# A change to a kernel

A Trainium2 kernel in raw Bass. Each change is traced through the code before it is run; then its result is given, and at the end why.

## The inputs

From the reference program:

~~~python
D_MODEL = 1024
BATCH = 1
SEQ = 1024
DEPTH = 1
DEC_BATCH = 8
DEC_SEQ = 16
PAST_LEN = 1024
CHUNK = 64
Q_BLOCK = 2 * CHUNK
N_HEADS = 16
HEAD_DIM = D_MODEL // N_HEADS
ATT_W = N_HEADS * HEAD_DIM
D_RNN = D_MODEL
RNN_BLOCKS = 16
RNN_BW = D_RNN // RNN_BLOCKS
CONV_W = 4
RG_C = 8.0
D_FF = ((8 * D_MODEL // 3 + 255) // 256) * 256
N_BRANCH = 2
N_MOD = 9
MACARON_W = 0.5
EPS = 1e-6
FGT_BIAS_INIT = 3.0
IN_COLS = 2 * D_RNN + 3 * ATT_W + N_HEADS + N_BRANCH * D_MODEL
IN_SPLITS = (D_RNN, 2 * D_RNN, 2 * D_RNN + ATT_W, 2 * D_RNN + 2 * ATT_W, 2 * D_RNN + 3 * ATT_W, 2 * D_RNN + 3 * ATT_W + N_HEADS, 2 * D_RNN + 3 * ATT_W + N_HEADS + D_MODEL)
kernel_name = 'hybrid_rglru_fox_macaron_stream_step'
~~~

The reference program's inputs, by name, type and shape:

~~~text
x_prompt: float32 [1, 1024, 1024]
x_sample: float32 [8, 16, 1024]
cache_k: float32 [1, 8, 1024, 16, 64]
cache_v: float32 [1, 8, 1024, 16, 64]
cache_logf: float32 [1, 8, 1024, 16]
state_conv: float32 [1, 8, 3, 1024]
state_rglru: float32 [1, 8, 1024]
c_prompt: float32 [1, 1024]
c_sample: float32 [8, 1024]
w_ada: float32 [1, 1024, 9216]
b_ada: float32 [1, 9216]
ffn1_norm: float32 [1, 1024]
ffn1_w1: float32 [1, 1024, 2816]
ffn1_w3: float32 [1, 1024, 2816]
ffn1_w2: float32 [1, 2816, 1024]
mix_norm: float32 [1, 1024]
w_in: float32 [1, 1024, 7184]
b_fgt: float32 [1, 16]
conv_w: float32 [1, 4, 1024]
conv_b: float32 [1, 1024]
rg_wa: float32 [1, 16, 64, 64]
rg_ba: float32 [1, 1024]
rg_wx: float32 [1, 16, 64, 64]
rg_bx: float32 [1, 1024]
rg_lam: float32 [1, 1024]
w_br_rnn: float32 [1, 1024, 1024]
w_br_att: float32 [1, 1024, 1024]
w_out: float32 [1, 1024, 1024]
ffn2_norm: float32 [1, 1024]
ffn2_w1: float32 [1, 1024, 2816]
ffn2_w3: float32 [1, 1024, 2816]
ffn2_w2: float32 [1, 2816, 1024]
final_norm: float32 [1024]
w_ada_f: float32 [1024, 2048]
b_ada_f: float32 [2048]
~~~

## The kernel

This version passes the check below. Parts that the changes do not touch are left out, as marked.

~~~python
import numpy as np
from contextlib import ExitStack
import concourse.bass as bass
from concourse import mybir
F32 = mybir.dt.float32
F32R = mybir.dt.float32r
ALU = mybir.AluOpType
ACT = mybir.ActivationFunctionType
D = 1024
TP, SB, ST = 1024, 8, 16
TS = SB * ST
T = TP + TS
PAST = 1024
H, HD = 16, 64
KT = D // 128
CH = 384
# ... lines 17 to 33 left out
def program(nc, ctx, a, o):
    def sb(stack, name, shape, dt=F32):
        return stack.enter_context(nc.sbuf_tensor(name, shape, dt))
    S = {}
# ... lines 38 to 54 left out
    def sem(name):
        name, _ = LATER.get(name, (name, 0))
        if name not in S:
            S[name] = ctx.enter_context(nc.semaphore(name))
        return S[name]
    psum = ctx.enter_context(nc.psum_tensor("psum", [128, 8 * 512], F32))
    ps = [psum[:, 512 * n:512 * n + 512] for n in range(8)]
# ... lines 62 to 183 left out
    NEWK = PAST // 128
# ... lines 185 to 223 left out
    ou = [sb(patf, f"ou{n}", [128, TP]) for n in range(2)]
# ... lines 225 to 229 left out
    before = 16 * TP + 2 * 8 * HD + 3 * 16 + 128
# ... lines 231 to 282 left out
    def mm3(eng, out, whi, wlo, ahi, alo, first, last, opens=None):
# ... lines 284 to 286 left out
        eng.matmul(out, whi, alo, start=False, stop=False)
        return eng.matmul(out, wlo, ahi, start=False, stop=last)
# ... lines 289 to 376 left out
    def setup_scalar(eng):
        eng.sem_inc(sem("proj_free"), 6)
        eng.sem_inc(sem("tok_moved"), 2)
        eng.sem_inc(sem("ri_moved"), 2)
        for n in range(2):
            eng.sem_inc(sem(f"tok_stored{n}"), 16)
            eng.sem_inc(sem(f"st_stored{n}"), 16)
            eng.sem_inc(sem(f"a_stored{n}"), 16)
# ... lines 385 to 414 left out
    def setup_gpsimd(eng):
        eng.sem_inc(sem("w_lo_done"), CREDIT)
# ... lines 417 to 420 left out
        eng.affine_select(out=ident[:], in_=ident[:], compare_op=ALU.not_equal, fill=1.0, base=0,
                          pattern=[[-1, 128]], channel_multiplier=1).then_inc(sem("const"), 1)
# ... lines 423 to 425 left out
        eng.affine_select(out=mask_f[:], in_=mask_f[:], compare_op=ALU.is_ge, fill=MASKED, base=0,
                          pattern=[[-1, 128]], channel_multiplier=1).then_inc(sem("const"), 1)
# ... lines 428 to 433 left out
        eng.affine_select(out=mask_f[0:ST, :].rearrange("p (h q) -> p h q", q=ST),
                          in_=mask_f[0:ST, :].rearrange("p (h q) -> p h q", q=ST), compare_op=ALU.not_equal,
                          fill=1.0, base=0, pattern=[[0, 8], [-1, ST]], channel_multiplier=1).then_inc(sem("const"), 1)
# ... lines 437 to 449 left out
    def setup_tensor(eng):
        eng.sem_inc(sem("w_used"), CREDIT - 1)
        eng.sem_inc(sem("x_turned"), CREDIT)
        eng.sem_inc(sem("pa_s"), 16)
# ... lines 454 to 522 left out
    def setup_vector(eng):
        eng.sem_inc(sem("x_moved"), CREDIT)
        eng.sem_inc(sem("y_free"), CREDIT)
# ... lines 526 to 602 left out
        eng.activation(stats(n, c), stats(n, c), ACT.Sqrt, scale=1.0 / D, bias=eps_col[:]).then_inc(sem("rms_ready"), 1)
# ... lines 604 to 662 left out
        bank = ps[STAT_BANKS[n][c]][:, CH // parts * part:CH // parts * (part + 1)]
        last = eng.reciprocal(bank, bank)
# ... lines 665 to 748 left out
    def wait_product(eng, f, p, w, j, s, first=False):
# ... lines 750 to 755 left out
    def wait_taken(eng, f, p, w, j, s, first=False):
# ... lines 757 to 767 left out
    def wait_step(eng, f, p, w, name, s, first=False):
# ... lines 769 to 790 left out
    def left_sum(eng, f, p, w, j, first=False):
# ... lines 792 to 800 left out
    def left_hi(eng, f, p, w, j, first=False):
# ... lines 802 to 849 left out
    def up_tensor(eng, f):
        def plain(n):
# ... lines 852 to 861 left out
            for which, bank in ((0, 2 * (n % 2)), (1, 2 * (n % 2) + 1)):
# ... lines 863 to 865 left out
                for k in range(KT):
                    opens = sem("w_used") if (n, which, k) == (0, 0, 0) else None
                    done = mm3(eng, ps[bank][:, 0:CH], whi[k], wlo[k], acts_hi[:, k, tokens_of(c)],
                               acts_lo[:, k, tokens_of(c)], k == 0, k == KT - 1, opens)
                if (n, which) == (5, 0):
                    done.then_inc(sem("w_used"), 1)
                if f == 1 and (n, which) == (0, 0):
                    norm_sum(eng, 2, 2)
            done.then_inc(sem("a_full"), 1)
        def product(p, w, j, s, first=False):
# ... lines 876 to 941 left out
        def keep(p, w, j, s, first=False):
# ... lines 943 to 946 left out
        def gate(p, j, s, first=False):
# ... lines 948 to 985 left out
        keep(0, 0, M1, 0, first=True)
        left_hi(eng, f, 0, 0, A22, first=True)
        keep(0, 0, M5, 0, first=True)
        gate(0, M2, 0, first=True)
        right_split_hi(eng, f, 1, T1)
        right_split_hi(eng, f, 1, T3)
        gate(0, M7, 0, first=True)
        right_split_hi(eng, f, 1, T2)
        right_split_hi(eng, f, 1, T4)
        gate(0, M3, 0, first=True)
        gate(0, M4, 0, first=True)
        keep(0, 0, M1, 1, first=True)
        left_hi(eng, f, 0, 1, A11)
        gate(0, M2, 1, first=True)
        left_hi(eng, f, 0, 1, A12)
        keep(0, 0, M5, 1, first=True)
        left_hi(eng, f, 0, 1, S1)
        left_hi(eng, f, 0, 1, S2)
        gate(0, M7, 1, first=True)
        left_hi(eng, f, 0, 1, S3)
        gate(0, M3, 1, first=True)
        left_hi(eng, f, 0, 1, S4)
        gate(0, M4, 1, first=True)
# ... lines 1009 to 1039 left out
        def out(p, w, j, s, other, first=False):
# ... lines 1041 to 1051 left out
        def c11(p, w, s, first=False):
# ... lines 1053 to 1055 left out
        def sum_u(p, w, s, first=False):
            wait_product(eng, f, p, w, M6, s, first)
            eng.tensor_tensor(m1[s][:], product_in(M6, s, first), m1[s][:], ALU.add).then_inc(sem("up_moved"), 1)
        def sum_v(p, w, s, first=False):
# ... lines 1060 to 1062 left out
        def sum_w(p, w, s, first=False):
            wait_product(eng, f, p, w, M7, s, first)
            eng.tensor_tensor(m1[s][:], product_in(M7, s, first), m1[s][:], ALU.add).then_inc(sem("up_step"), 1)
        def c22(p, w, s, first=False):
            wait_step(eng, f, p, w, "V", s, first)
            out(p, w, M7, s, m5[s][:], first)
        def c12(p, w, s, first=False):
            wait_product(eng, f, p, w, M3, s, first)
            out(p, w, M3, s, m5[s][:], first)
        def c21(p, w, s, first=False):
# ... lines 1073 to 1128 left out
        left_sum(eng, f, 0, 0, S1, first=True)
        left_sum(eng, f, 0, 0, S2, first=True)
# ... lines 1131 to 1138 left out
        left_sum(eng, f, 0, 0, S3, first=True)
        left_sum(eng, f, 0, 0, S4, first=True)
        right_split_lo(eng, f, 0, T4)
        c11(0, 0, 0, first=True)
        right_sum(eng, f, 1, T3)
        right_sum(eng, f, 1, T1)
        sum_u(0, 0, 0, first=True)
        right_sum(eng, f, 1, T2)
        sum_v(0, 0, 0, first=True)
        sum_w(0, 0, 0, first=True)
        c22(0, 0, 0, first=True)
        right_sum(eng, f, 1, T4)
        c12(0, 0, 0, first=True)
        right_split_lo(eng, f, 1, T1)
        c21(0, 0, 0, first=True)
        right_split_lo(eng, f, 1, T2)
        c11(0, 0, 1, first=True)
        left_sum(eng, f, 0, 1, S1)
        sum_u(0, 0, 1, first=True)
        sum_v(0, 0, 1, first=True)
        left_sum(eng, f, 0, 1, S2)
        sum_w(0, 0, 1, first=True)
        c22(0, 0, 1, first=True)
        left_sum(eng, f, 0, 1, S3)
        c12(0, 0, 1, first=True)
        left_sum(eng, f, 0, 1, S4)
        c21(0, 0, 1, first=True)
# ... lines 1166 to 1265 left out
    def load_down(eng, f, i, raw, p=None):
# ... lines 1267 to 1635 left out
    def add_gated(eng, bank, xt, d, c, gate, done, step):
# ... lines 1637 to 1642 left out
        last = eng.scalar_tensor_tensor(xt[:, d, t0:t0 + cp], bank[:, 0:cp], mods[:, gate, d, 0:1],
                                        xt[:, d, t0:t0 + cp], ALU.mult, ALU.add)
# ... lines 1645 to 1648 left out
        last.then_inc(sem(done), 1)
# ... lines 1650 to 1799 left out
        def body(i, first, last=False):
# ... lines 1801 to 1904 left out
    class Steps:
        def __init__(self, eng, name, base):
            self.eng, self.sem, self.base, self.n = eng, sem(name), base, 0
        def done(self, instruction):
# ... lines 1909 to 1913 left out
    def proj_vector(eng):
        eng.sem_inc(sem("rnn_done"), 2)
# ... lines 1916 to 1929 left out
        def body(i, first):
# ... lines 1931 to 1933 left out
            for t in range(2):
# ... lines 1935 to 1937 left out
                s.done(eng.memset(xpad[t][:, 0:PAD], 0.0))
# ... lines 1939 to 1941 left out
                s.done(eng.tensor_copy(xs_[:, :, 0:PAD], cs[:, :, :, ds(tile, 1)].rearrange("p s j n -> p s (j n)")))
                s.settle()
                for j in range(CONV_W):
                    w = channel(G_CONVW + KT * j, t)
                    for out, src in ((xc[t][:, 0:TP], xpad[t][:, j:j + TP]), (out_s, xs_[:, :, j:j + ST])):
                        if j == 0:
                            s.done(eng.tensor_scalar(out, src, w, channel(G_CONVB, t), ALU.mult, ALU.add))
                        else:
                            s.done(eng.scalar_tensor_tensor(out, src, w, out, ALU.mult, ALU.add))
# ... lines 1951 to 1956 left out
            for t in range(2):
# ... lines 1958 to 1960 left out
                s.done(eng.tensor_tensor(it[t][:], it[t][:], xc[t][:], ALU.mult))
                s.settle()
                s.done(eng.tensor_scalar(xc[t][:], rt[t][:], 1.0, None, ALU.add))
                s.settle()
                s.done(eng.reciprocal(xc[t][:], xc[t][:]))
                s.done(eng.tensor_scalar(rt[t][:], rt[t][:], -1.0, 1.0, ALU.mult, ALU.add))
                s.settle()
                s.done(eng.tensor_tensor(root, root, xc[t][:], ALU.mult))
                s.done(eng.tensor_tensor(rt[t][:], rt[t][:], xc[t][:], ALU.mult))
                s.settle()
                s.done(eng.tensor_tensor(it[t][:], it[t][:], root, ALU.mult))
                first_a, first_u = rt[t][:, TP:T:ST], it[t][:, TP:T:ST]
                s.done(eng.tensor_tensor(tmp8[t][:], first_a, h0[:].rearrange("p (s n) -> p s n", s=SB)[:, :, ds(tile, 1)].rearrange("p s n -> p (s n)"), ALU.mult))
                s.settle()
                s.done(eng.tensor_tensor(first_u, first_u, tmp8[t][:], ALU.add))
                s.done(eng.memset(first_a, 0.0))
                s.settle()
                s.done(eng.tensor_tensor_scan(xc[t][:], rt[t][:], it[t][:], 0.0, ALU.mult, ALU.add))
# ... lines 1979 to 1988 left out
    SLOTS = 12
# ... lines 1990 to 2070 left out
    def mix_tensor(eng):
# ... lines 2072 to 2106 left out
        def turn_probs(v, blocks):
            eng.wait_ge(sem("sa_exp"), v + 1)
            for kb in blocks:
                n = 128 if kb < NEWK else ST
                last = eng.transpose(psum[0:n, base + 128 * kb:base + 128 * kb + 128], sp[:, 128 * kb:128 * kb + n], ident[:])
            last.then_inc(sem("sa_pt"), 1)
        def weighted(v):
# ... lines 2114 to 2117 left out
            for kb in range(NEWK + 1):
                for p in range(4):
                    probs, val = ((spT[:, kb, 32 * p:32 * p + 32], vc[:, kb, 128 * p:128 * p + 128]) if kb < NEWK else
                                  (spT[0:ST, kb, 32 * p:32 * p + 32], vn[:, 128 * p:128 * p + 128]))
                    last = eng.matmul(psum[32 * p:32 * p + 32, base + 1280:base + 1408], probs, val,
                                      start=(kb == 0), stop=(kb == NEWK), skip_group_check=True)
# ... lines 2124 to 2127 left out
        def piece(i, s, first, last):
            u, b, g, at = unit_of(i, s)
            keys = s < WINDOWS * SLOTS
            done = not (first and s < SLOTS)
# ... lines 2132 to 2135 left out
            if done and at == 4:
                turn_probs(u - 1, (0, 1, 2, 3, 8))
            if done and at == 5:
# ... lines 2139 to 2143 left out
            if done and at == 7:
                weighted(u - 1)
            if done and at == 9:
# ... lines 2147 to 2152 left out
        def body(i, first=False, last=False):
# ... lines 2154 to 2175 left out
        body(0, first=True)
# ... lines 2177 to 2179 left out
    def mix_scalar(eng):
        def piece(i, s, first, last):
            u, b, g, at = unit_of(i, s)
            keys = s < WINDOWS * SLOTS
            done = not (first and s < SLOTS)
# ... lines 2185 to 2190 left out
            if done and at == 1:
# ... lines 2192 to 2194 left out
            if done and at == 4:
# ... lines 2196 to 2199 left out
            if done and at == 5:
# ... lines 2201 to 2203 left out
        def body(i, first=False, last=False):
# ... lines 2205 to 2226 left out
        body(0, first=True)
# ... lines 2228 to 2242 left out
        def body(i, first=False):
# ... lines 2244 to 2256 left out
        body(0, first=True)
        with eng.Fori(1, N_IT) as i:
            body(i)
    def mix_vector(eng):
# ... lines 2261 to 2264 left out
        def piece(i, s, first, last):
            u, b, g, at = unit_of(i, s)
            keys = s < WINDOWS * SLOTS
            done = not (first and s < SLOTS)
# ... lines 2269 to 2275 left out
            if done and at == 4:
# ... lines 2277 to 2281 left out
            if done and at == 8:
# ... lines 2283 to 2288 left out
            if done and at == 10:
                output(i, s // SLOTS - 1, u)
# ... lines 2291 to 2297 left out
        def output(i, w, u):
            b, g = i * 2 + w // 2, w % 2
            eng.wait_ge(sem("sa_o_turned"), u)
            out = psum[:, base + 1408:base + 1536].rearrange("p (k n) -> p k n", k=4)
            for half in range(2):
                rows = slice(64 * half, 64 * half + 64)
                last = eng.tensor_copy(att_s[rows, 4 * g:4 * g + 4, ds(b * ST, ST)], out[rows, :, ST * half:ST * half + ST])
            last.then_inc(sem("sa_out"), 1)
        def body(i, first=False, last=False):
# ... lines 2307 to 2310 left out
        body(0, first=True)
# ... lines 2312 to 2332 left out
            if j == 1:
                eng.wait_ge(sem("a_lo"), NC)
                head_loads(eng, 0, 0)
                head_bias(eng, 0, 0)
                head_values(eng, 0, 0)
            if j == 2:
                merge_loads_ahead(eng)
            for t in range(2):
                out(j, t)
                if j < 3:
                    gate_in(j + 1, t)
        eng.wait_ge(sem("state_out_ready"), 2)
        cp = o["conv_prompt"][0, 0]
        cs = o["conv_sample"][0].rearrange("s j d -> (s j) d")
        for dst, r0, r1 in ((cp, 0, 3), (cs, 3, 27), (o["rglru_prompt"][0], 27, 28), (o["rglru_sample"][0], 28, 36)):
            eng.dma_start(dst, state_out[r0:r1, :]).then_inc(sem("states_stored"), 16)
        eng.dma_start(shift_dram, state_out[64:64 + NSEQ, :]).then_inc(sem("states_stored"), 16)
    def brr_tensor(eng):
        for j in range(4):
            for n in range(6):
                t, c = n // 3, n % 3
                q = 6 * j + n
                if j == 0:
                    if n < 4:
                        eng.wait_ge(sem("proj_free"), G_BRR - 4 + n + 1 + 6)
                    if t == 0:
                        eng.wait_ge(sem("a_lo"), c + 1)
                else:
                    eng.wait_ge(sem("br_free"), q - 6 + 1)
                if n == 0:
                    wait_block(eng, B_BRR + j)
                whi, wlo = wcols(PAIR_SLOTS[j % 2][2], t)
                for k in range(KT):
                    last = mm3(eng, ps[n][:, 0:CH], whi[k], wlo[k], acts_hi[:, k, tokens_of(c)],
                               acts_lo[:, k, tokens_of(c)], k == 0, k == KT - 1,
                               sem("w_used") if (n, k) == (0, 0) else None)
                last.then_inc(sem("br_full"), 1)
            if j == 1:
                eng.wait_ge(sem("states_ready"), 2 * N_IT)
                eng.wait_ge(sem("sa_out"), UNITS)
                mods_ready(eng, 3)
                for half in range(2):
                    for k in range(4):
                        eng.transpose(ps[6 + half][0:36, 128 * k:128 * k + 128], states[:, 4 * half + k, :], ident[:])
                        last = eng.matmul(ps[6 + half][64:64 + NSEQ, 128 * k:128 * k + 128],
                                          mods[:, NORM_MODS[3][0], 4 * half + k, :], ident[:], start=True, stop=True)
                last.then_inc(sem("state_rows_turned"), 1)
    def brr_scalar(eng):
        for j in range(1, 4):
            split_hi(eng, B_BRR + j, PAIR_SLOTS[j % 2], BRR_RAWS[j % 2] + j // 2)
        eng.wait_ge(sem("state_rows_turned"), 1)
        for half in range(2):
            cols_ = slice(512 * half, 512 * half + 512)
            eng.activation(state_out[0:36, cols_], ps[6 + half][0:36, :], ACT.Copy)
            eng.activation(state_out[64:64 + NSEQ, cols_], ps[6 + half][64:64 + NSEQ, :],
                           ACT.Copy).then_inc(sem("state_out_ready"), 1)
    def brr_gpsimd(eng):
        for j in range(1, 4):
            split_lo(eng, B_BRR + j, PAIR_SLOTS[j % 2])
    def brr_vector(eng):
        for c in range(NC):
            eng.wait_ge(sem("a_hi"), c + 1)
            eng.tensor_tensor(acts_lo[:, :, tokens_of(c)], a_stage[c][:],
                              acts_hi[:, :, tokens_of(c)].bitcast(F32), ALU.subtract).then_inc(sem("a_lo"), 1)
        for j in range(4):
            for n in range(6):
                t, c = n // 3, n % 3
                eng.wait_ge(sem("br_full"), 6 * j + n + 1)
                if c == 0:
                    eng.wait_ge(sem(f"gate_loaded{t}"), 16 * (j + 1))
                eng.tensor_tensor(st[t][:, tokens_of(c)], ps[n][:, 0:CH], st[t][:, tokens_of(c)], ALU.mult).then_inc(sem("br_free"), 1)
    PAIRS = H // 2
    STEPS = 16
    QUARTERS = 8
    UNITS_BEFORE = (0, 1, 2, 3, 4, 6, 8, 10)
    HEAD_UNITS = 12
    vs_ = [v[:].rearrange("p (k n) -> p k n", n=128) for v in vs]
    pT_hi = [w[:].rearrange("p (k n) -> p k n", n=256) for w in w_hi[0:2]]
    pT_lo = [w[:].rearrange("p (k n) -> p k n", n=256) for w in w_lo[0:2]]
    def units_of(i, k):
# ... lines 2413 to 2419 stand in the diff
        v_rows = o["v_prompt"][0, 0].rearrange("(m p) h d -> p m (h d)", p=128)
        eng.dma_start(vh[hh][:], v_rows[:, :, ds(hd * 64, 64)]).then_inc(sem(f"vh_loaded{hh}"), 16)
    def head_loads(eng, i, ahead):
        for half in range(2):
            rows = slice(64 * half, 64 * half + 64)
            eng.dma_start(kf[rows, :], k_dram[ds(i * 128 + ahead * 64, 64), 0:TP]).then_inc(sem("kq_loaded"), 16)
            eng.dma_start(qf[rows, :], q_dram[ds(i * 128 + ahead * 64, 64), 0:TP]).then_inc(sem("kq_loaded"), 16)
    def att_sync(eng):
        for t in range(2):
            eng.wait_ge(sem(f"z1_stored{t}"), 64)
        eng.wait_ge(sem("states_stored"), 80)
        def keys_values(i, hh, ahead):
            hd = i * 2 + hh + ahead
            eng.wait_ge(sem("pa_split"), hd - 1 + 2)
            head_loads(eng, i, hh + ahead)
            if ahead == 2:
                eng.wait_ge(sem("v_split"), 2 * hd - 2)
            head_values(eng, hd, (hh + ahead) % 2)
        def store_inverse(i, hh):
            hd = i * 2 + hh
            eng.wait_ge(sem("rec_moved"), hd + 1)
            eng.dma_start(rec_dram[ds(hd, 1), :].rearrange("o (q p) -> q (o p)", p=128), rec_rows[:]).then_inc(sem("rec_stored"), 16)
        def load_inverse(i, hh):
            hd = i * 2 + hh
            rows = slice(64 * hh, 64 * hh + 64)
            eng.wait_ge(sem("a_lo"), NC + 1)
            eng.wait_ge(sem("pair_scaled"), i + 1)
            eng.wait_ge(sem("rec_stored"), hd * 16 + 16 + 32)
            eng.dma_start(rb[rows, :], rec_dram[ds(hd, 1), :].to_broadcast([64, TP])).then_inc(sem("rb_loaded"), 16)
        def move_low(i, hh):
            rows = slice(64 * hh, 64 * hh + 64)
            other = slice(64 - 64 * hh, 128 - 64 * hh)
            eng.wait_ge(sem("pair_split"), i + 1)
            eng.wait_ge(sem("pa_o"), i * 8 + 4 * hh + 4 + 2)
            eng.dma_start(lw[rows, :], ou[hh][other, :]).then_inc(sem(f"lw_loaded{hh}"), 16)
        def body(i, first=False, last=False):
            for hh in range(2):
                hd = i * 2 + hh
                if first and hh == 0:
                    keys_values(i, 0, 1)
                if not (last and hh == 1):
                    eng.wait_ge(sem("pa_max"), i * 16 + 8 * hh + 16)
                    head_bias(eng, hd + 1, 1 - hh)
                prev = (i if hh else i - 1, 1 - hh)
                if not (first and hh == 0):
                    store_inverse(*prev)
                    move_low(*prev)
                    load_inverse(*prev)
                if not last:
                    keys_values(i, hh, 2)
        body(0, first=True)
        with eng.Fori(1, PAIRS - 1) as i:
            body(i)
        body(PAIRS - 1, last=True)
        store_inverse(PAIRS - 1, 1)
        move_low(PAIRS - 1, 1)
        load_inverse(PAIRS - 1, 1)
    def att_tensor(eng):
        def scores(i, k):
            hh, qi = k // 8, k % 8
            keys = 128 * (qi + 1)
            if qi == 0:
                eng.wait_ge(sem("pa_split"), i * 2 + hh + 2)
            eng.wait_ge(sem("pa_max"), i * 16 + k - 2 + 1 + 16)
            lhs = q_hl[hh][:, 128 * qi:128 * qi + 128]
            for c0 in range(0, keys, 512):
                c1 = min(c0 + 512, keys)
                out = psum[:, 1024 * (k % 2) + c0:1024 * (k % 2) + c1]
                eng.matmul(out, lhs, k_hi[hh][:, c0:c1], start=True, stop=False)
                last = eng.matmul(out, lhs, k_lo[hh][:, c0:c1], start=False, stop=c1 < keys)
            last = eng.matmul(psum[:, 1024 * (k % 2) + keys - 128:1024 * (k % 2) + keys], ident_r[:], causal_r[:],
                              start=False, stop=True)
            last.then_inc(sem("pa_s"), 1)
# ... lines 2493 to 2499 stand in the diff
                for kb in range(k0, k1):
                    last = eng.transpose(ps[bank_of(k, n)][:, 128 * (kb - k0):128 * (kb - k0) + 128],
                                         pr[k % 4][:, 128 * kb:128 * kb + 128], ident[:])
                last.then_inc(sem("pa_t"), 1)
        def values(i, q, low):
            j, hh = q % 4, q // 4
            done = i * 2 * HEAD_UNITS + (HEAD_UNITS * hh + (UNITS_BEFORE + (HEAD_UNITS,))[2 * j + 2])
            if not low:
                if j == 0:
                    eng.wait_ge(sem("v_split"), i * 4 + 2 * hh + 2)
# ... lines 2510 to 2521 stand in the diff
            for k in range(STEPS):
                if k + 2 < STEPS:
                    scores(i, k + 2)
                elif not last:
                    scores(i + 1, k + 2 - STEPS)
                turn(i, k, first)
                if k >= 2:
                    values(i, (k - 2) // 2, k % 2 == 1)
                elif not first:
                    values(i - 1, QUARTERS - 1, k == 1)
        eng.wait_ge(sem("br_free"), 20)
        scores(0, 0)
        eng.wait_ge(sem("br_free"), 22)
        scores(0, 1)
        eng.wait_ge(sem("br_free"), 24)
        eng.wait_ge(sem("state_out_ready"), 2)
        body(0, first=True)
        with eng.Fori(1, PAIRS - 1) as i:
            body(i)
        body(PAIRS - 1, last=True)
# ... lines 2542 to 2548 stand in the diff
        eng.wait_ge(sem("pa_s"), hd * 8 + 8)
        eng.activation(k_hi[hh][:], kf[:], ACT.Copy)
        eng.activation(q_hl[hh][:], qf[:], ACT.Copy).then_inc(sem("pa_hi"), 1)
    def att_scalar(eng):
        eng.wait_ge(sem("br_full"), 24)
        eng.activation(acts_hi[:, :, TP:T], att_s[:], ACT.Copy).then_inc(sem("a_hi"), 1)
        def exp(i, k):
            hh, qi = k // 8, k % 8
            keys = 128 * (qi + 1)
            if qi == 0:
                eng.wait_ge(sem("pa_rec"), i * 2 + hh - 1 + 2)
            eng.wait_ge(sem("pa_max"), i * 16 + k + 1 + 16)
            eng.activation(pr[k % 4][:, 0:keys], pr[k % 4][:, 0:keys], ACT.Exp, bias=stat[:, k % 4, 0:1], scale=-1.0,
                           accum_out=ssum[:, hh, qi:qi + 1]).then_inc(sem("pa_exp"), 1)
        def body(i, first=False, last=False):
            if first:
                exp(i, 0)
            for k in range(STEPS):
                if k + 1 < STEPS:
                    exp(i, k + 1)
                elif not last:
                    exp(i + 1, 0)
                hh, qi = k // 8, k % 8
                q = k // 2
                for n, (e, k0, k1) in enumerate(units_of(i, k)):
                    eng.wait_ge(sem("pa_t"), e + 1)
                    if not (first and q < 2):
                        eng.wait_ge(sem("pa_vh"), i * 8 + q - 1)
                    eng.activation(pT_hi[q % 2][:, k0:k1, 128 * (qi % 2):128 * (qi % 2) + 128],
                                   ps[bank_of(k, n)][:, 0:128 * (k1 - k0)].rearrange("p (k n) -> p k n", n=128),
                                   ACT.Copy).then_inc(sem("pa_h"), 1)
                if k == 1:
                    split_head_hi(eng, i, i * 2 + 1, 1)
                if k == 9 and not last:
                    split_head_hi(eng, i, i * 2 + 2, 0)
                if k == 13 and last:
                    eng.wait_ge(sem("v_split"), 4 * PAIRS)
                    eng.wait_ge(sem("pa_s"), 16 * PAIRS + 16)
                    split_hi(eng, B_BRA, BRA_FIRST_SLOT, BRA_RAWS[0])
        body(0, first=True)
        with eng.Fori(1, PAIRS - 1) as i:
            body(i)
        body(PAIRS - 1, last=True)
        last = PAIRS - 1
        eng.wait_ge(sem("pair_scaled"), PAIRS + 1)
        eng.activation(acts_hi[:, last, 0:TP], lw[:], ACT.Copy).then_inc(sem("pair_hi"), 1)
    def split_head_lo(eng, hd, hh):
        eng.wait_ge(sem("pa_hi"), hd + 1)
        eng.tensor_tensor(k_lo[hh][:], kf[:], k_hi[hh][:].bitcast(F32), ALU.subtract).then_inc(sem("pa_k_lo"), 1)
        eng.wait_ge(sem("pa_k_lo"), hd + 1)
        low = slice(64, 128)
        eng.tensor_tensor(q_hl[hh][low, :], qf[low, :], q_hl[hh][low, :].bitcast(F32), ALU.subtract).then_inc(sem("pa_split"), 1)
        eng.wait_ge(sem("pa_split"), hd + 2)
    def split_values(eng, i, hd, hh, first=False):
        main, rest = slice(64 * hh, 64 * hh + 64), slice(64 - 64 * hh, 128 - 64 * hh)
        eng.wait_ge(sem(f"vh_loaded{hh}"), i * 16 + 16)
        if not first:
            eng.wait_ge(sem("pa_vl"), hd * 4 - 4)
        eng.tensor_tensor(vs_[hh][:, :, main], vh[hh][:], ones[:, 0:HD].unsqueeze(1).to_broadcast([128, TP // 128, HD]), ALU.mult).then_inc(sem("v_split"), 1)
        eng.wait_ge(sem("v_split"), 2 * hd + 1)
        eng.tensor_tensor(vs_[hh][:, :, rest], vh[hh][:], vs_[hh][:, :, main].bitcast(F32), ALU.subtract).then_inc(sem("v_split"), 1)
    def add_low(eng, i, hh):
        hd = i * 2 + hh
        rows = slice(64 * hh, 64 * hh + 64)
        eng.wait_ge(sem(f"lw_loaded{hh}"), i * 16 + 16)
        return eng.tensor_tensor(lw[rows, :], ou[hh][rows, :], lw[rows, :], ALU.add).then_inc(sem("pair_added"), 1)
    def scale_pair(eng, i):
        eng.wait_ge(sem("pair_added"), i * 2 + 2)
        eng.wait_ge(sem("rb_loaded"), i * 32 + 32)
        eng.tensor_tensor(lw[:], lw[:], rb[:], ALU.mult).then_inc(sem("pair_scaled"), 1)
        eng.wait_ge(sem("pair_scaled"), i + 2)
    def att_gpsimd(eng):
        eng.sem_inc(sem("pair_scaled"), 1)
        eng.sem_inc(sem("pair_split"), 1)
        eng.sem_inc(sem("pa_split"), 1)
        split_head_lo(eng, 0, 0)
        split_values(eng, 0, 0, 0, first=True)
        eng.wait_ge(sem("a_hi"), NC + 1)
        eng.wait_ge(sem("v_split"), 2)
        eng.tensor_tensor(acts_lo[:, :, TP:T], att_s[:], acts_hi[:, :, TP:T].bitcast(F32), ALU.subtract).then_inc(sem("a_lo"), 1)
        def pair(i):
            scale_pair(eng, i)
            hi = acts_hi[:, ds(i, 1), 0:TP].rearrange("p o t -> p (o t)")
            lo = acts_lo[:, ds(i, 1), 0:TP].rearrange("p o t -> p (o t)")
            eng.tensor_copy(hi, lw[:]).then_inc(sem("pair_hi"), 1)
            eng.wait_ge(sem("pair_hi"), i + 1)
            eng.tensor_tensor(lo, lw[:], hi.bitcast(F32), ALU.subtract).then_inc(sem("pair_split"), 1)
        def body(i, first=False, last=False):
            split_head_lo(eng, i * 2 + 1, 1)
            split_values(eng, i, i * 2 + 1, 1, first=first)
            if not first:
                eng.wait_ge(sem("v_split"), i * 4 + 4)
                add_low(eng, i - 1, 1)
                pair(i - 1)
                eng.wait_ge(sem("pair_split"), i + 1)
            if not last:
                split_head_lo(eng, i * 2 + 2, 0)
                split_values(eng, i + 1, i * 2 + 2, 0)
            if not last:
                eng.wait_ge(sem("v_split"), i * 4 + 6)
            add_low(eng, i, 0)
            if not last:
                eng.wait_ge(sem("pair_added"), i * 2 + 1)
        body(0, first=True)
        with eng.Fori(1, PAIRS - 1) as i:
            body(i)
        body(PAIRS - 1, last=True)
# ... lines 2656 to 2662 stand in the diff
        eng.wait_ge(sem("states_stored"), 80)
        def maxima(i, k):
            hh, qi = k // 8, k % 8
            keys = 128 * (qi + 1)
            eng.wait_ge(sem("pa_s"), i * 16 + k + 1 + 16)
            if qi == 0:
                eng.wait_ge(sem(f"kbias_loaded{hh}"), i * 16 + 16)
            eng.memset(wait_marks[:, k % 4:k % 4 + 1], 0.0)
            eng.tensor_tensor_reduce(pr[k % 4][:, 0:keys], psum[:, 1024 * (k % 2):1024 * (k % 2) + keys],
                                     kbias[hh][:, 0:keys], 1.0, 3e38, ALU.add, ALU.min, stat[:, k % 4, 0:1]).then_inc(sem("pa_max"), 1)
        def rec_out(hd, bank):
            eng.wait_ge(sem("rec_stored"), hd * 16 + 32)
            eng.tensor_copy(rec_rows[:], bank[0:8, 384:512]).then_inc(sem("rec_moved"), 1)
        def lows(i, k, first):
            qi, q = k % 8, k // 2
            for n, (e, k0, k1) in enumerate(units_of(i, k)):
                eng.wait_ge(sem("pa_h"), e + 1)
                if not (first and q < 2):
                    eng.wait_ge(sem("pa_vl"), i * 8 + q - 1)
                if k == 10 or (k == 2 and not first):
                    rec_out(i * 2 + k // 10 - 1, ps[bank_of(k, n)])
                cols_ = slice(128 * (qi % 2), 128 * (qi % 2) + 128)
                eng.tensor_tensor(pT_lo[q % 2][:, k0:k1, cols_],
                                  ps[bank_of(k, n)][:, 0:128 * (k1 - k0)].rearrange("p (k n) -> p k n", n=128),
                                  pT_hi[q % 2][:, k0:k1, cols_].bitcast(F32), ALU.subtract).then_inc(sem("pa_l"), 1)
        def output(i, q, first=False):
            hh, j = q // 4, q % 4
# ... lines 2690 to 2696 stand in the diff
            eng.reciprocal(srec[:, hh, :], ssum[:, hh, :]).then_inc(sem("pa_rec"), 1)
        def body(i, first=False, last=False):
            for k in range(STEPS):
                if k + 2 < STEPS:
                    maxima(i, k + 2)
                elif not last:
                    maxima(i + 1, k + 2 - STEPS)
                lows(i, k, first)
                if k in (0, 2) and not first:
                    output(i - 1, k // 2 + 6)
                if k >= 4 and k % 2 == 0:
                    output(i, (k - 4) // 2, first)
                if k == 8:
                    inverse(i, 0)
                if k == 0 and not first:
                    inverse(i - 1, 1)
        maxima(0, 0)
        maxima(0, 1)
        body(0, first=True)
        with eng.Fori(1, PAIRS - 1) as i:
            body(i)
        body(PAIRS - 1, last=True)
        last = PAIRS - 1
        inverse(last, 1)
        eng.wait_ge(sem("state_rows_turned"), 2)
        rec_out(2 * PAIRS - 1, ps[4])
        output(last, 6)
        output(last, 7)
        add_low(eng, last, 1)
        scale_pair(eng, last)
        eng.wait_ge(sem("pair_hi"), PAIRS)
        eng.tensor_tensor(acts_lo[:, last, 0:TP], lw[:], acts_hi[:, last, 0:TP].bitcast(F32), ALU.subtract).then_inc(sem("pair_split"), 1)
    def pair_block(name):
        w = kview(a[name][0])
        return lambda j: w[:, :, 256 * j:256 * j + 256]
    def merge_loads_ahead(eng):
        load_block(eng, B_BRA, PAIR_SLOTS[0], pair_block("w_br_att")(0))
    def merge_sync(eng):
        eng.wait_ge(sem("pa_vl"), 8 * PAIRS)
        load_block(eng, B_BRA + 1, PAIR_SLOTS[1], pair_block("w_br_att")(1))
        def gate(q):
            n = merge_order(B_BRA, q // 6)[q % 6]
            tile, c = q // 6 * 2 + n // 3, n % 3
            if q >= 2:
                eng.wait_ge(sem("m_free"), q - 1)
            eng.dma_start(gb_t[q % 2][:], gb_dram[128 * tile:128 * tile + 128, tokens_of(c)]).then_inc(sem(f"gate_loaded{q % 2}"), 16)
        def z_in(d):
            eng.dma_start(zt[d][:], z1_dram[128 * d:128 * d + 128, :]).then_inc(sem("z1_loaded" if d < 3 else "z1_rest_loaded"), 16)
        gate(0)
        for d in range(3):
            z_in(d)
        eng.wait_ge(sem("pair_split"), PAIRS + 1)
        gate(1)
        z_in(3)
        load_block(eng, B_BRA + 2, PAIR_SLOTS[0], pair_block("w_br_att")(2))
        z_in(4)
        gate(2)
        gate(3)
        for d in range(5, KT):
            z_in(d)
        for q in range(4, 24):
            gate(q)
            if q == 6:
                load_block(eng, B_BRA + 3, PAIR_SLOTS[1], pair_block("w_br_att")(3))
            if q in (12, 18):
                j = q // 6 - 2
                load_block(eng, B_OUT + j, PAIR_SLOTS[j], pair_block("w_out")(j))
            if q == 13:
                eng.dma_start(x[:].rearrange("p k t -> p (k t)"), x_dram).then_inc(sem("x_again"), 16)
        for j in (2, 3):
            load_block(eng, B_OUT + j, PAIR_SLOTS[j % 2], pair_block("w_out")(j))
    def merge_order(block0, j):
        by_chunk = (block0, j) in ((B_BRA, 3), (B_OUT, 0), (B_OUT, 3))
        return (0, 3, 1, 4, 2, 5) if by_chunk else tuple(range(6))
    def merge_tensor(eng):
        for block0, done in ((B_BRA, "m_free"), (B_OUT, "o_free")):
            for j in range(4):
                for at, n in enumerate(merge_order(block0, j)):
                    t, c = n // 3, n % 3
                    if block0 == B_OUT and j == 0:
                        eng.wait_ge(sem("m_free"), 18 + at + 1)
                        if t == 0:
                            eng.wait_ge(sem("z_lo"), 8 * c + 8)
                    elif j == 0:
                        if at == 0:
                            eng.wait_ge(sem("pair_split"), PAIRS)
                            eng.wait_ge(sem("a_lo"), NC + 1)
                        if at == 4:
                            eng.wait_ge(sem("rec_moved"), 2 * PAIRS)
                    else:
                        eng.wait_ge(sem(done), 6 * (j - 1) + merge_order(block0, j - 1).index(n) + 1)
                    if at == 0:
                        wait_block(eng, block0 + j)
                    late = (block0, j) == (B_BRA, 0)
                    whi, wlo = wcols(BRA_FIRST_SLOT[2] if late else PAIR_SLOTS[j % 2][2], t)
                    for k in range(KT - late):
                        last = mm3(eng, ps[n][:, 0:CH], whi[k], wlo[k], acts_hi[:, k, tokens_of(c)],
                                   acts_lo[:, k, tokens_of(c)], k == 0, k == KT - 1,
                                   sem("w_used") if (at, k) == (0, 0) else None)
                    if late and at == 5:
                        eng.wait_ge(sem("pair_split"), PAIRS + 1)
                        for g in range(6):
                            whi, wlo = wcols(BRA_FIRST_SLOT[2], g // 3)
                            last = mm3(eng, ps[g][:, 0:CH], whi[KT - 1], wlo[KT - 1], acts_hi[:, KT - 1, tokens_of(g % 3)],
                                       acts_lo[:, KT - 1, tokens_of(g % 3)], False, True)
                            last.then_inc(sem("m_full"), 1)
                    if not late:
                        last.then_inc(sem("m_full"), 1)
                    if (block0, j) == (B_OUT, 3) and at in (2, 4):
                        norm_sum(eng, 2, at // 2 - 1)
# ... lines 2807 to 2987 left out
~~~

## The check

Each version is built for the chip and then run in the instruction-level simulator with its race detector on. The run must end, and the outputs must be finite and agree with the reference within bounds. A version can fail by a data race, a semaphore race, a deadlock, NaN or inf, wrong values, a read of memory that it has not written, or a refusal by the build. The simulator fills memory that was never written with NaN and refuses most reads of bytes that still belong to an earlier tile. The race detector takes semaphore waits and drains, with what follows from them, as order. Queue order serves between TensorE's matmuls and transposes, except in the row-tile case below; on another engine it does not order a compute instruction's write after an earlier compute instruction's read, whatever the distance. It also counts as data races, when nothing orders them, two engines on one PSUM bank and 32-partition quadrant, reads included; two matmuls from different row tiles of one tiling mode into one bank and quadrant; and two Pool instructions in which different Q7 cores both read or both write the same 16 partitions, the cores being counted from each operand's start partition. A wait on an engine's compute instruction covers its earlier compute instructions. Most reads of SBUF or PSUM bytes last written under another tensor's name are refused, padding included.

## Change 1, to the kernel above

~~~diff
--- before.py
+++ after.py
@@ -2413,7 +2413,9 @@
         first = i * 2 * HEAD_UNITS + (HEAD_UNITS * (k // 8) + UNITS_BEFORE[k % 8])
         return [(first + n, 4 * n, min(4 * n + 4, k % 8 + 1)) for n in range(k % 8 // 4 + 1)]
     def bank_of(k, n):
-        return 4 + (UNITS_BEFORE[k % 8] + n) % 2
+        return (4, 5, 7)[(UNITS_BEFORE[k % 8] + n) % 3]
+    def value_bank(q):
+        return ps[6][:, 256 * (q % 2):256 * (q % 2) + 256]
     def head_bias(eng, hd, hh):
         eng.dma_start(kbias[hh][:], bias_dram[ds(hd, 1), :].to_broadcast([128, TP])).then_inc(sem(f"kbias_loaded{hh}"), 16)
     def head_values(eng, hd, hh):
@@ -2493,7 +2495,7 @@
         def turn(i, k, first):
             eng.wait_ge(sem("pa_exp"), i * 16 + k + 1)
             for n, (e, k0, k1) in enumerate(units_of(i, k)):
-                eng.wait_ge(sem("pa_l"), e - 1 + 2)
+                eng.wait_ge(sem("pa_l"), e - 2 + 3)
                 if k == 10 or (k == 2 and not first):
                     eng.wait_ge(sem("pa_rec"), i * 2 + k // 10 + 2)
                     eng.transpose(ps[bank_of(k, n)][0:8, 384:512], srec[:, 1 - k // 10, :], ident[:])
@@ -2510,12 +2512,12 @@
                 eng.wait_ge(sem("pa_o"), i * 8 + q - 2 + 1 + 2)
                 eng.wait_ge(sem("pa_h"), done)
             else:
-                eng.wait_ge(sem("pa_l"), done + 2)
+                eng.wait_ge(sem("pa_l"), done + 3)
             probs = (pT_lo if low else pT_hi)[q % 2]
             n = 2 * j + 2
             for kb in range(n):
                 q0 = 128 if kb == n - 1 else 0
-                last = eng.matmul(ps[6 + q % 2][:, q0:256], vs_[hh][:, kb, :], probs[:, kb, q0:256],
+                last = eng.matmul(value_bank(q)[:, q0:256], vs_[hh][:, kb, :], probs[:, kb, q0:256],
                                   start=(not low and kb == 0), stop=(low and kb == n - 1))
             last.then_inc(sem("pa_vl" if low else "pa_vh"), 1)
         def body(i, first=False, last=False):
@@ -2542,7 +2544,7 @@
         values(PAIRS - 1, QUARTERS - 1, False)
         values(PAIRS - 1, QUARTERS - 1, True)
         eng.wait_ge(sem("pa_rec"), 2 * PAIRS + 2)
-        eng.wait_ge(sem("pa_l"), PAIRS * 2 * HEAD_UNITS + 2)
+        eng.wait_ge(sem("pa_l"), PAIRS * 2 * HEAD_UNITS + 3)
         eng.transpose(ps[4][0:8, 384:512], srec[:, 1, :], ident[:]).then_inc(sem("state_rows_turned"), 1)
     def split_head_hi(eng, i, hd, hh):
         eng.wait_ge(sem("kq_loaded"), hd * 64 + 64)
@@ -2656,7 +2658,7 @@
         split_lo(eng, B_BRA, BRA_FIRST_SLOT)
     def att_vector(eng):
         eng.sem_inc(sem("pa_max"), 16)
-        eng.sem_inc(sem("pa_l"), 2)
+        eng.sem_inc(sem("pa_l"), 3)
         eng.sem_inc(sem("pa_o"), 2)
         eng.sem_inc(sem("pa_rec"), 2)
         eng.sem_inc(sem("rec_stored"), 32)
@@ -2690,7 +2692,7 @@
             eng.wait_ge(sem("pa_vl"), i * 8 + q + 1)
             if j == 0 and not first:
                 eng.wait_ge(sem("pair_added"), i * 2 + hh - 1)
-            eng.tensor_copy(ou[hh][:, 256 * j:256 * j + 256], ps[6 + q % 2][:, 0:256]).then_inc(sem("pa_o"), 1)
+            eng.tensor_copy(ou[hh][:, 256 * j:256 * j + 256], value_bank(q)).then_inc(sem("pa_o"), 1)
         def inverse(i, hh):
             hd = i * 2 + hh
             eng.wait_ge(sem("pa_exp"), i * 16 + 8 * hh + 8)
~~~

### Trace

1. The hunks in order.
 - `bank_of` goes from banks 4 and 5 to `(4, 5, 7)` by unit modulo 3. The new `value_bank(q)` is half `q % 2` (256 columns) of bank 6.
 - In `turn`, the wait on `pa_l` goes from `e - 1 + 2` to `e - 2 + 3`.
 - In `values`, the low wait goes from `done + 2` to `done + 3`, and the output moves from bank `6 + q % 2` to `value_bank(q)`.
 - At the tail of `att_tensor`, the total wait on `pa_l` takes 3 in place of 2.
 - In `att_vector`, the credit on `pa_l` goes from 2 to 3.
 - In `output`, the source becomes `value_bank(q)`.

2. `bank_of` and unit numbers. `UNITS_BEFORE` is (0,1,2,3,4,6,8,10), with 12 units per head and 24 per pair. Both 12 and 24 divide by 3, so the local index modulo 3 agrees with the global unit number modulo 3. Steps 0, 1, 2, 3 use banks 4, 5, 7, 4. Step 4 has units 4 and 5 in banks 5 and 7. Step 7 has units 10 and 11 in banks 5 and 7. The next head starts at unit 12, bank 4. The rotation has no break across heads or pairs.

3. Is the `turn` wait right for three banks? Unit e reuses the bank of unit e-3. The wait is `pa_l >= e + 1`, of which 3 is credit, so e-2 real increments are needed and units 0..e-3 are subtracted. For e = 0, 1, 2 the values 1, 2, 3 are met by credit. For e = 3 one real increment, unit 0, is required. The `lows` read of unit e-3 follows its `pa_h`, so ScalarE is finished with the bank too. This closes at `eng.wait_ge(sem("pa_l"), e - 2 + 3)`.

4. Do the other waits on `pa_l` keep their meaning? The low half of `values` needs `done` real increments and asks `done + 3`. The tail asks for 192 real ones plus 3. The credit is `eng.sem_inc(sem("pa_l"), 3)` on VectorE, the engine that makes the `.then_inc(sem("pa_l"), 1)` in `lows`. The counts agree. The printed lines have no other wait on `pa_l`.

5. Does the looser turn wait expose `pT_hi`? ScalarE overwrites `pT_hi[q % 2]` at step 2q, last used for q-2 at steps 2q-4 and 2q-3. It waits for `pa_t` of unit e. Before that turn, TensorE has passed `values(q - 2, low)` at its step 2q-1, which waits for `pa_l >= done + 3`, covering every subtraction of q-2. TensorE's own high matmuls are covered by `pa_vh`. For q = 2: ScalarE's step 4 follows turn 4, which follows values(0, low) at step 3. The suspicion closes there.

6. The reciprocal rows. For k = 2 and k = 10, `UNITS_BEFORE[2]` is 2, so `bank_of` gives bank 7. The single unit holds three blocks, columns 0:384, and the transpose of `srec` takes 384:512 in the same bank. `rec_out` waits on `pa_h` for that unit before reading and precedes the `pa_l` increment that frees the bank. The final pair of accesses names bank 4 explicitly, after the full `pa_l` count. In the merge, bank 4 still waits for `rec_moved`. These close.

7. Bank 7 on entry. Before, it held state rows read by ScalarE in `brr_scalar`. `att_tensor` waits for `state_out_ready >= 2` before `body(0, first=True)`, so the first turn into bank 7 (unit 2) comes after both copies. This closes at that wait.

8. Bank 6 as a shared accumulator bank: do two groups overlap in `has_written`? TensorE issues values(q, high) and values(q, low) before values(q+1, high), as `body` calls them at k = 2q+2, 2q+3, 2q+4. The group of q is closed when the `start` of q+1 clears the bank's bits. The Trainium skill's PSUM page says `first_mm` clears bits and not data, so the finished half keeps its values. The first block of each group has kb = 0; its q0 is 0 because n >= 2, so all 256 columns are written first. Arithmetic is sound.

9. Bank 6 with two engines: can `output(q-1)` read while `values(q)` writes? In `values`, the high half waits
 `eng.wait_ge(sem("pa_o"), i * 8 + q - 2 + 1 + 2)`,
 unchanged. Its credit is 2, so i*8+q-1 real increments are asked: outputs through q-2. `output(q-1)` is not among them.
 At i = 0, q = 0 the value is 1, and at q = 1 it is 2; the credit meets both. In the old code q = 1 wrote bank 7 and `output(0)` read bank 6, so nothing more was needed. Now both are in bank 6, columns 256:512 against 0:256.

10. Does another chain supply the order? TensorE at k = 4 runs `scores(0, 6)`, `turn(0, 4)`, then `values(0, 1, False)`. VectorE at k = 4 runs `maxima(0, 6)`, `lows(0, 4)`, then `output(0, 0)`.
 - `scores(0, 6)` waits for `pa_max >= 6 - 2 + 1 + 16`, that is `maxima(0, 4)`, made by VectorE at its k = 2, before `output(0, 0)`.
 - `turn(0, 4)` handles units 4 and 5 and waits for `pa_l >= 5` and `6`, so real increments 2 and 3: units through 2, from VectorE's k = 2. `pa_exp >= 5` comes through ScalarE from `maxima(0, 4)`.
 - `values(0, 1, False)` has j = 1, so done = `(UNITS_BEFORE + (12,))[4]` = 4, and waits for `pa_h >= 4`: ScalarE on units 0..3.
 None of these descends from `output(0, 0)`. In the other direction, `output(0, 0)` waits for `pa_vl >= 1`, which is the low half of q = 0 and does not include values(0, 1, high).

11. The low half of q = 1 at TensorE's k = 5: it waits for `pa_l >= 4 + 3`, units 0..3, from VectorE's k = 3. `scores(0, 7)` wants `pa_max` of `maxima(0, 5)`, also from k = 3. `turn(0, 5)` has units 6 and 7 and asks real increments 4 and 5, units 0..4; unit 4 is subtracted in `lows(0, 4)`, still before `output(0, 0)`. The second group of matmuls is therefore not ordered after the copy either.

12. A middle trip, i = 3, q = 5: the `pa_o` wait is 24+5-2+1+2 = 30, of which 28 real, outputs through q = 3. `output(3, 4)` and `values(3, 5, False)` both use bank 6, with no wait between. The last, i = 7, q = 7: 56+7+1 = 64, real 62, outputs through q = 5 of the pair; `output(last, 6)` stands after `rec_out` in VectorE's tail, and `values(PAIRS - 1, QUARTERS - 1, False)` does not wait for it.

13. Does the column split save it? The matmul writes `value_bank(q)` over all 128 partitions and the copy reads all 128, so every quadrant is shared. The PSUM page of the Trainium skill states that TensorE writing and VectorE reading one bank and quadrant raises a collision even at disjoint columns; hence different halves give no protection.

14. Weighing. The new bank rotation, its credits and the entry and exit of bank 7 hold. The value banks do not: `output(0, 0)` and `values(0, 1, False)` touch bank 6 from two engines with no path in either direction, starting in the first pair and repeating each quarter. No deadlock, build limit or value error precedes it: the waits are all reachable and the operands remain within one bank at fp32. The forecast is a PSUM bank conflict reported as a data race.

Verdict before the run: it fails with a data race (chance of passing: 3 in 100).

### Result

The version failed with a data race.

~~~text
PsumBankConflict: PSUM bank conflict (core 0): DVE READ(psum) and the earlier PE WRITE(psum) both use PSUM bank 6, partitions 0-31, and nothing orders them: the earlier instruction is PE instruction #12180 and engine DVE is only synchronized with PE instructions through #12176.
Prior Instruction I-13523 :  PE Matmult out=[dt.float32@psum_set+3456:[[4096, 128], [1, 128]]] in=[dt.float32r@w_hi1_set+896:[[2048, 128], [1, 128]], dt.float32r@vs0_set+384:[[1024, 128], [1, 128]]] start_tensor_calc=False stop_tensor_calc=False tile_size=(128, 128) tile_position=(0, 0)  update:S[pa_vh]++1
Current Instruction I-20636 : DVE TensorCopy wait:S[pa_vl]>=1 out=[dt.float32@ou0_set:[[1024, 128], [1, 256]]] in=[dt.float32@psum_set+3072:[[4096, 128], [1, 256]]]  update:S[pa_o]++1
Prior Instruction Traceback:
  File 
~~~

## Trying a fix

Steps 9 and 10 found this: PE #12180 (`psum_set+3456`) is of `values(0, 1, False)`; the DVE copy (`psum_set+3072`) is `output(0, 0)`, both in bank 6. The `pa_o` wait must count output q-1; VectorE's tail must then run `output(last, 6)` before waiting on `state_rows_turned`.

~~~diff
--- before.py
+++ after.py
@@ -2510,5 +2510,5 @@
                 if j == 0:
                     eng.wait_ge(sem("v_split"), i * 4 + 2 * hh + 2)
-                eng.wait_ge(sem("pa_o"), i * 8 + q - 2 + 1 + 2)
+                eng.wait_ge(sem("pa_o"), i * 8 + q - 1 + 1 + 2)
                 eng.wait_ge(sem("pa_h"), done)
             else:
@@ -2721,7 +2721,7 @@
         last = PAIRS - 1
         inverse(last, 1)
+        output(last, 6)
         eng.wait_ge(sem("state_rows_turned"), 2)
         rec_out(2 * PAIRS - 1, ps[4])
-        output(last, 6)
         output(last, 7)
         add_low(eng, last, 1)
~~~

With credit 2, the wait now needs i*8+q real copies, through q-1, so no write to bank 6 can meet an earlier copy. The risk is deadlock: `output(q-1)` needs only the low half of q-1 and turns TensorE issues before `values(q)`. In the tail, `state_rows_turned` comes after the last values, which would wait on `output(last, 6)`; the move breaks that cycle. The bank rotation holds, so a pass is likely. Chance of passing: 90 in 100.

The patched version passed the check.

The pass confirms the two edits together: the race is gone and the tail ends. It proves neither edit alone, and the patched version was not run on a chip. The patch cures the fault. It gives up the overlap of the copy of q-1 with the products of q, high and low, while the three transpose banks and the halved value bank stay. The printed lines show no further place to mend. The reason given against deadlock was incomplete: in VectorE's order `output(q-1)` also stands behind a `maxima`, whose scores TensorE issues before `values(q)`, and for j = 0 outside the first pair it waits for `pair_added`, which of the outputs needs only those of the previous pair.

## Why change 1 failed

The deciding rule, that two engines may not use one bank and quadrant unordered, comes from the check's description and the PSUM page of the Trainium skill. Before the change, `ps[6 + q % 2]` put neighbouring quarters in different banks, so a wait through q-2 sufficed.

On a chip the run would go wrong if the accesses overlap: the PSUM page reports error 1004 and wrong reads even at disjoint columns.

The trace in hindsight. The forecast was right. Step 9 decided it, and steps 10, 11 and 13 closed the ways out: no other semaphore orders the pair, and column halves do not help. The message names the very pair of step 10. Step 14 goes too far with "repeating each quarter", and the last case of step 12 is no instance of the fault: before `output(last, 6)` VectorE waits for `state_rows_turned` >= 2, which TensorE reaches only after both halves of the last `values`, so in the failing version that copy is ordered after them. That same wait is why the tail had to be reordered in the patched version. The patched version keeps the three-bank rotation and the `pa_l` credit of 3, and its pass supports steps 2 to 7 in the simulator. The failing run stopped before the later trips of step 12.

To carry over. When two alternating PSUM buffers are folded into halves of one bank, recount the writer's reuse wait: where both touch a common quadrant, that wait or another chain must order the writes against the other engine's read of the previous half, not only of the same half. Then check that each such read can still occur before the writer needs it, at the tail too.
